# A change to a kernel

A Trainium2 kernel in raw Bass. Each change is traced through the code before it is run; then its result is given, and at the end why.

## The inputs

From the reference program:

~~~python
D_MODEL = 1024
BATCH = 1
SEQ = 512
DEPTH = 2
N_A = DEPTH // 2
N_B = DEPTH - N_A
N_VRES = max(N_A - 1, 0)
HEAD_DIM = 64
N_HEADS = D_MODEL // HEAD_DIM
D_FF = 4 * D_MODEL
DECAY_LORA = 64
AAA_LORA = 64
MV_LORA = 32
GATE_LORA = 160
Q_BLOCK = 128
N_MOD = 6
NORM_EPS = 1e-6
GN_EPS = 64e-5
L2_EPS = 1e-12
CTX_LEN = 256
GRID_W = 64
N_MIXERS = 2
EXPAND = 2
D_INNER = EXPAND * D_MODEL
MLSTM_HEADS = 4
MLSTM_HEAD_DIM = D_INNER // MLSTM_HEADS
CHUNK = 64
CONV_K = 3
FOURIER_GROUPS = 8
FOURIER_GROUP_DIM = D_INNER // FOURIER_GROUPS
N_MLSTM_LAYERS = (DEPTH + 1) // 2
N_FOURIER_LAYERS = DEPTH // 2
LAST_MLSTM = ((DEPTH - 1) // N_MIXERS) * N_MIXERS
EPS = 1e-6
H = MLSTM_HEADS
DH = MLSTM_HEAD_DIM
_drawn_inputs = setup_inputs
def setup_inputs(seed=0):
    out = dict(first_inputs(seed))
    for name, value in second_inputs(seed + 1).items():
        if name != "x":
            out[name + "_2"] = value
    return out
def setup_inputs(seed=0):
    import zlib
    import numpy as np
    out = dict(_drawn_inputs(seed))
    spreads = {}
    factors = {'rw_w1': 8.0,
     'rw_w2': 8.0,
     'rw_kk': 3.925,
     'rw_ka': 3.745,
     'rw_lnw': 4.175,
     'rw_lnb': 6.234,
     'kv_norm_g': 8.0,
     'kv_mod_b': 8.0,
     'kv_kg': 8.0,
     'fx_qg': 8.0,
     'm_conv_b_2': 2.97,
     'm_b_i_2': 8.0}
    for name, (base, spread) in spreads.items():
        noise = np.random.default_rng([zlib.crc32(name.encode()), seed]).standard_normal(out[name].shape)
        drawn = base * np.exp(spread * noise) if base else spread * noise
        out[name] = __import__('jax').numpy.asarray(drawn.astype(out[name].dtype))
    for name, factor in factors.items():
        out[name] = (out[name] * factor).astype(out[name].dtype)
    return out
~~~

## The kernel

This version passes the check below. Parts that the changes do not touch are left out, as marked.

~~~python
from contextlib import ExitStack
import numpy as np
import concourse.bass as bass
from concourse import mybir
F32 = mybir.dt.float32
F32R = mybir.dt.float32r
ACT = mybir.ActivationFunctionType
ALU = mybir.AluOpType
AX = mybir.AxisListType
ds = bass.ds
P = 128
T = 512
D = 1024
KT = D // P
TX = 256
TA = TX + T
# ... lines 17 to 19 left out
CH = 64
# ... lines 21 to 46 left out
        up, down = x["mlp_up"][i], x["mlp_down"][i]
# ... lines 48 to 131 left out
    same = i[:, None] // 64 == i[None] // 64
# ... lines 133 to 189 left out
        at = 0
# ... lines 191 to 204 left out
    def up(self, sem):
        self.made[sem] = self.made.get(sem, 0) + 1
        self.latest = sem
        return sem, 1
# ... lines 209 to 218 left out
    def need(self, sem, k=1):
        self.took[sem] = self.took.get(sem, 0) + k
        return sem, self.book.base.get(sem, 0) + self.took[sem]
# ... lines 222 to 255 left out
    def sem(self, name):
        if name not in self.sems:
            self.sems[name] = self.ctx.enter_context(self.nc.semaphore(name))
        return self.sems[name]
# ... lines 260 to 280 left out
def program(nc, A, out, plan, vat, cat):
    ctx = ExitStack()
    with ctx:
        book = Book(nc, ctx)
        PE, AC, VE, GP, SP = book.engines
        sem = book.sem
        signal = book.flag
        def fixed(name, shape, dt=F32):
            return ctx.enter_context(nc.sbuf_tensor(name, shape, dt))
# ... lines 290 to 311 left out
        def tiles(name, at, n=None, dt=F32, shape=None):
            shape = shape or [P, n, T]
            words = int(np.prod(shape[1:]))
            assert at * T + words <= NT * T, (name, at, words, NT)
            if name not in named:
                named[name] = nc.alloc_sbuf_tensor_at(name, shape, dt, offset=off0 + at * 2048)
            return named[name]
        ps = ctx.enter_context(nc.psum_tensor("ps", [P, 8, 512], F32))
# ... lines 320 to 325 left out
        ident, ones, head = C("ident"), C("ones"), C("head")
        raws = [kind for kind, _, n in plan for _ in range(n)]
        source, firsts, at = [], {}, {"split": 0, "made": 0}
# ... lines 329 to 374 left out
        def split_weights(pool, upto):
            upto = min(upto, n_split)
            while sent["pool"] < upto:
                q = r = sent["pool"]
                n = 1 if q < SPL or q - SPL < turn["done"] else upto - q
                def one(k, i):
# ... lines 381 to 386 left out
                    pool.tensor_tensor(wlo[:, s], wraw[:, f], whi[:, s].bitcast(F32),
                                       ALU.subtract).then_inc(w_split, 1)
# ... lines 389 to 405 left out
        def block_of(e, q, i, xhi, xlo, nk, width, tokens=((0, T),), k0=0, first=True, final=True, m0=0, mn=None,
                     open_bank=None, tell=True, bank_free=None, tile_ready=None):
            s = q % SPL
            turn["begun"] = max(turn["begun"], q + 1)
            wh = whi[:, s, :nk * width].rearrange("p (k c) -> p k c", k=nk)
            wl = wlo[:, s, :nk * width].rearrange("p (k c) -> p k c", k=nk)
            e.wait_ge(w_split, q + i + 1)
            told = not tell
            for m in range(width // P if mn is None else mn):
                for a, (t0, nt) in enumerate(tokens):
                    if open_bank is None or first:
                        b = turn["acc"] % turn["banks"]
                        turn["acc"] += 1
                        for w in (bank_free() if bank_free else PE.again(acc_free[b])):
                            e.wait_ge(*w)
                        if open_bank is not None:
                            open_bank[m] = b
                    else:
                        b = open_bank[m]
                    mc = slice((m0 + m) * P, (m0 + m + 1) * P)
                    for k in range(nk):
                        if tile_ready and m == 0 and a == 0:
                            e.wait_ge(*tile_ready(k))
                        passes = ((wh, xhi), (wh, xlo), (wl, xhi))
                        for j, (w, x) in enumerate(passes):
                            o = e.matmul(ps[:, b, :nt], w[:, k, mc], x[:, k0 + k, t0:t0 + nt],
                                         start=first and k == 0 and j == 0,
                                         stop=final and k == nk - 1 and j == 2)
                            if not told:
                                o.then_inc(w_used, 1)
                                told = True
                    if final:
                        o.then_inc(*PE.up(acc_ready))
        def block_by_tile(e, q, xhi, xlo, tile_ready, tokens=((0, T),), bank_free=None):
# ... lines 440 to 451 left out
            for k in range(KT):
                for w in tile_ready(k):
                    e.wait_ge(*w)
                for a, (m, t0, nt, b) in enumerate(accs):
# ... lines 456 to 461 left out
                    if k == KT - 1:
                        o.then_inc(*PE.up(acc_ready))
        def tokens_of(e, q, i, xhi, xlo, nk=8, width=256):
# ... lines 465 to 468 left out
            for t in range(T // P):
# ... lines 470 to 480 left out
                o.then_inc(*PE.up(acc_ready))
# ... lines 482 to 496 left out
        def square(e, k, src, squared, summed, ring=None):
# ... lines 498 to 506 left out
        def root(e, rooted, at=7):
# ... lines 508 to 517 left out
        def norm_of_x(gain, shift, fresh=True):
# ... lines 519 to 531 left out
            def on_dve(e):
# ... lines 533 to 535 left out
                for k in range(KT + 1):
# ... lines 537 to 541 left out
                    if k:
                        e.wait_ge(*rounded.at(k))
                        e.scalar_tensor_tensor(hl[:, k - 1], ps[:, 4 + (k - 1) % 3], shift(k - 1),
                                               hh[:, k - 1].bitcast(F32), ALU.add, ALU.subtract).then_inc(*parted.inc())
# ... lines 546 to 674 left out
        with nc.Block() as block:
# ... lines 676 to 683 left out
            decays, decayed, step = signal("decays_made"), signal("tile_decayed"), signal("own_step")
# ... lines 685 to 757 left out
            def _(dve):
# ... lines 759 to 768 left out
                def mix_low(n):
                    j, k = mixes[n]
                    dve.wait_ge(*mix_high.at(n + 1))
                    dve.tensor_tensor(mix_to[j][1][:, k], ps[:, 5 + n % 2], mix_to[j][0][:, k].bitcast(F32),
                                      ALU.subtract).then_inc(*mix_ready.inc())
# ... lines 774 to 782 left out
                def hidden_low(n, x, lo, hi):
                    dve.wait_ge(*hid_high.at(n + 1))
                    dve.tensor_tensor(lo, x, hi.bitcast(F32), ALU.subtract).then_inc(*hid_ready.inc())
                def stepped(o):
                    o.then_inc(*step.inc())
# ... lines 788 to 791 left out
                def inverse_lengths(j):
# ... lines 793 to 796 left out
                    dve.wait_ge(*step.at(n))
                    dve.reciprocal(part(kk_inv[:, 1]), part(kk_inv[:, 0])).then_inc(*kk_inverted.inc())
                def decay(g):
# ... lines 800 to 818 left out
                    dve.wait_ge(*step.at(n))
                    m = stepped(dve.tensor_tensor(ps[:, 5], ps[:, 5], ax, ALU.mult))
                    dve.wait_ge(*step.at(m))
# ... lines 822 to 857 left out
            def _(act):
# ... lines 859 to 879 left out
                def read_out(dst, func, bias=0.0, rows=slice(0, P)):
                    b = bank()
                    act.wait_ge(*AC.need(acc_ready))
                    act.activation(dst, ps[rows, b], func, bias=bias).then_inc(*AC.up(acc_free[b]))
# ... lines 884 to 963 left out
        d_blk, d_inv, d_turn = (nc.dram_tensor(n, (2, P, 1024), F32, kind="Internal").ap()
# ... lines 965 to 1011 left out
        before = {name: order[i - 7][0] for i, (name, _) in enumerate(order) if i >= 7}
# ... lines 1013 to 1082 left out
        with nc.Block() as block:
# ... lines 1084 to 1113 left out
            def project_tensor(pe):
# ... lines 1115 to 1119 left out
                pe.wait_ge(*PE.need(sem("x_ready"), KT))
# ... lines 1121 to 1142 left out
            def project_vector(dve):
# ... lines 1144 to 1153 left out
                for k in range(KT + 1):
# ... lines 1155 to 1161 left out
                    if k:
                        dve.wait_ge(*VE.need(sem("rounded")))
                        dve.tensor_tensor(hl[:, k - 1], yg[:, (k - 1) % 2], hh[:, k - 1].bitcast(F32),
                                          ALU.subtract).then_inc(*VE.up(sem("x_ready")))
# ... lines 1166 to 1189 left out
            def _(sp):
# ... lines 1191 to 1193 left out
                def blocks_out(hf):
                    sp.wait_ge(*by_dve.at(nth["GB", 4 * hf + 3, 1][1]))
                    src = arena[:, A_t(4 * hf):A_t(4 * hf) + 4].rearrange("p a (i t) -> p (a i) t", t=CH)
                    for q in range(4):
                        dst = d_blk[hf, 32 * q:32 * q + 32].rearrange("i (s t) -> s i t", t=32)
                        sp.dma_start(dst, src[32 * q:32 * q + 32, :, 32 * (q % 2):32 * (q % 2) + 32]).then_inc(*blk_out.dma())
# ... lines 1200 to 1202 left out
                def inverse_back(hf):
# ... lines 1204 to 1209 left out
                    dst = arena[:, A_t(4 * hf):A_t(4 * hf) + 4].rearrange("p a (i t) -> p (a i) t", t=CH)
                    for q in range(4):
                        src = d_inv[hf, 32 * q:32 * q + 32].rearrange("i (s t) -> s i t", t=32)
                        sp.dma_start(dst[32 * q:32 * q + 32, :, 32 * (q % 2):32 * (q % 2) + 32], src).then_inc(*inv_in.dma())
# ... lines 1214 to 1252 left out
            def _(pe):
# ... lines 1254 to 1344 left out
                def corrected(p):
                    begin(("FG", p, 0), ("FG", p, 1), after=(("T12", p // 2),))
                    step = AT_t(p) - AV_t(p)
# ... lines 1348 to 1356 left out
                def transfer(p):
                    begin(("EP", p, 0), ("EP", p, 1), after=(("FG", p, 0), ("FG", p, 1)))
                    step = BT_t(p) - RB_t(p)
# ... lines 1360 to 1476 left out
            def _(act):
# ... lines 1478 to 1480 left out
                def copied(unit, dst):
                    act.activation(dst, source(unit), ACT.Copy).then_inc(*by_act.inc())
# ... lines 1483 to 1552 left out
            def _(dve):
# ... lines 1554 to 1566 left out
                def masked(unit, planes):
                    h = unit[2]
                    src = source(unit).rearrange("p (c a t) -> p c a t", a=2, t=CH)
                    dst = planes.rearrange("p a (c h t) -> p c a h t", h=2, t=CH)[:, :, :, h]
                    mask = C("mrec").rearrange("p (b a t) -> p b a t", b=1, a=2).broadcast_to([P, 4, 2, CH])
                    taken(dve.tensor_tensor(dst, src, mask, ALU.mult))
                def front(p):
                    step = RB_t(p) - A_t(p)
# ... lines 1575 to 1682 left out
        def mlp_phase(layer, gain_no, context=False):
# ... lines 1684 to 1686 left out
            with nc.Block() as block:
# ... lines 1688 to 1841 left out
                def _(dve):
                    def up_tile(n):
# ... lines 1844 to 1846 left out
                        dve.tensor_tensor(midl[n // KT % 2][:, n % KT], rsq[:, n % 4],
                                          midh[n // KT % 2][:, n % KT].bitcast(F32), ALU.subtract).then_inc(*mid_low.inc())
# ... lines 1849 to 1900 left out
        with nc.Block() as block:
# ... lines 1902 to 1941 left out
            def _(dve):
# ... lines 1943 to 1949 left out
                dve.tensor_tensor(f16[:, 2], f16[:, 2], f16[:, 1], ALU.subtract).then_inc(*VE.up(chain))
# ... lines 1951 to 1971 left out
        sums = fixed("sums", [P, 4, 2, 4])
# ... lines 1973 to 1975 left out
        with nc.Block() as block:
# ... lines 1977 to 2005 left out
            def _(pe):
                made = [0]
                def bank_free():
# ... lines 2009 to 2190 left out
            def _(dve):
                def low_of(j):
                    dve.wait_ge(*root_high.at(j + 1))
                    dve.tensor_tensor(rms_split[LOW, j], lengths[j][:], rms_split[:16, j].bitcast(F32), ALU.subtract).then_inc(*rows_made.inc())
# ... lines 2195 to 2223 left out
                def part(i):
                    dve.wait_ge(*rounded.at(i + 1))
                    dve.tensor_tensor(ol[:, i], otile[:], oh[:, i].bitcast(F32), ALU.subtract).then_inc(*parted.inc())
# ... lines 2227 to 2265 left out
        h2h, h2l = (tiles(n, a, dt=F32R, shape=[P, KT, TA]) for n, a in (("h2h", 8), ("h2l", 20)))
        LAT = slice(TX, TA)
# ... lines 2268 to 2284 left out
        spans = ((0, TX), (TX, T))
# ... lines 2286 to 2289 left out
        for h in range(HM):
# ... lines 2291 to 2295 left out
            for i, n in enumerate(score_order(h)):
                order += [("s", h, n)] + [("v", HM - 1, i)] * (h == HM - 2)
        place = {what: j for j, what in enumerate(order)}
        parted_tiles = [what for what in order if what[0] == "q"]
        low_place = {what: j for j, what in enumerate(parted_tiles)}
        read_place = {what: j for j, what in enumerate(
            w for w in order if w not in low_place and w[:2] != ("v", HM - 1))}
        phase_start()
        with nc.Block() as block:
# ... lines 2305 to 2324 left out
            CX = slice(0, TX)
            def h_of(n):
                what, k = h_items[n]
                if what == "ctx":
                    return ctx_sb[:, k], coef[:, 6, k:k + 1], ps[:, 6, :TX], ada0[:, 1, k:k + 1], k, CX, TX
                return x_sb[:, k], lat_gain[:, k:k + 1], ps[:, 7], ada0[:, 0, k:k + 1], k, LAT, T
# ... lines 2331 to 2337 left out
            def _(sp):
                sp.wait_ge(*x_final.at(KT))
                sp.dma_start(d_keep, x_sb[:]).then_inc(*x_kept.dma())
                load_weights(sp, firsts["qk0"][0])
# ... lines 2342 to 2346 left out
            def _(pool):
                def low(h, m):
                    pool.wait_ge(*xc_high(h, m))
                    pool.tensor_tensor(xcl[:, m], xcs[m], xch[:, m].bitcast(F32),
                                       ALU.subtract).then_inc(*GP.up(sem("xc_ready")))
                split_weights(pool, firsts["xm1"][1] + 1)
                low(0, 0)
                low(0, 1)
                split_weights(pool, firsts["xm1"][1] + 2)
                low(0, 2)
                split_weights(pool, firsts["qk0"][1] + 1)
                low(0, 3)
                split_weights(pool, firsts["qk3"][1] + 1)
                split_weights(pool, ahead(*names)[1])
            @block.tensor
            def _(pe):
                made = [0]
                def bank_free():
                    made[0] += 1
                    return [taken(*order[made[0] - 1 - NACC])] if made[0] > NACC else []
                def tile_bank():
                    b = turn["acc"] % turn["banks"]
                    turn["acc"] += 1
                    for w in bank_free():
                        pe.wait_ge(*w)
                    return b
                def turn_values(h, n):
                    b = tile_bank()
                    for m in range(4):
                        o = pe.transpose(ps[:, b, P * m:P * m + P], xms[h % 2][:, m, P * n:P * n + P], ident)
                    o.then_inc(*PE.up(acc_ready))
                def xm_of(h):
                    if h == 0:
                        block_by_tile(pe, firsts["xm0"][1], h2h, h2l, h_ready, tokens=spans, bank_free=bank_free)
                        block_of(pe, firsts["xm0"][1] + 1, 0, h2h, h2l, KT, 256, tokens=spans, bank_free=bank_free)
                        return
                    for m in range(4):
                        block_of(pe, firsts[f"xm{h}"][1] + m // 2, 0, h2h, h2l, KT, 256, tokens=spans, m0=m % 2, mn=1,
                                 tell=m % 2 == 0, bank_free=bank_free)
# ... lines 2386 to 2390 left out
                for to, sp_, of in ((7, spread2, stat2[:, 2]), (6, spread, stat[:, 1])):
# ... lines 2392 to 2394 left out
                    for t in range(4):
                        o = pe.matmul(ps[:, to, P * t:P * t + P], of[:, t:t + 1].broadcast_to([P, P]), ident, start=True, stop=True)
# ... lines 2397 to 2399 left out
                for h in range(HM):
# ... lines 2401 to 2403 left out
                    if h < HM - 1:
                        pe.wait_ge(*PE.need(sem("xc_ready"), 4))
                    qb = firsts[f"qk{h}"][1]
                    qk_hi, qk_lo = (w[:, qb % SPL].rearrange("p (k c) -> p k c", k=4) for w in (whi, wlo))
                    pe.wait_ge(w_split, qb + 1)
                    for m in range(4):
                        b = tile_bank()
                        for k in range(4):
                            if h == HM - 1 and m == 0:
                                pe.wait_ge(*last_low[0].at(k + 1))
                            for j, (w, x) in enumerate(((qk_hi, xch), (qk_hi, xcl), (qk_lo, xch))):
                                o = pe.matmul(ps[:, b], w[:, k, P * m:P * m + P], x[:, k, LAT], start=k == 0 and j == 0,
# ... lines 2416 to 2418 left out
                        o.then_inc(*PE.up(acc_ready))
# ... lines 2420 to 2425 left out
                    for b, (t0, nt_) in zip((4, 5), spans):
                        for j, src in enumerate((xm, xch, xcl)):
# ... lines 2428 to 2434 left out
                    for i, s in enumerate(score_order(h)):
                        b = tile_bank()
                        for m in range(4):
                            for j, (x, q) in enumerate(((xch, qh), (xch, ql), (xcl, qh))):
                                o = pe.matmul(ps[:, b], x[:, m, P * s:P * s + P], q[:, m], start=m == 0 and j == 0,
                                              stop=m == 3 and j == 2)
                        o.then_inc(*PE.up(acc_ready))
# ... lines 2442 to 2444 left out
            def _(act):
                def read_out(dst, n, **kw):
                    b = bank()
                    act.wait_ge(*AC.need(acc_ready))
                    act.activation(dst, ps[:, b, :n], ACT.Copy, **kw).then_inc(*AC.up(acc_taken))
# ... lines 2450 to 2452 left out
                def silu(h, m):
# ... lines 2454 to 2456 left out
                    act.dma_start(d_x[h, :, m], xcs[m][:, LAT]).then_inc(*AC.up16(sem(f"skip_sent{m}")))
                def high_x(m, part=slice(0, TA)):
# ... lines 2459 to 2467 left out
                def high_of(dst):
                    b = bank()
                    act.wait_ge(*AC.need(acc_ready))
                    act.activation(dst, ps[:, b].rearrange("p (k c) -> p k c", c=P), ACT.Copy).then_inc(*high_made.inc())
                def round_h(n):
                    src, gain, norm, shift, k, part, width = h_of(n)
                    act.wait_ge(*scaled.at(n + 1))
                    act.activation(h2h[:, k, part], ps[:, 4 + n % 2, :width], ACT.Identity, bias=shift).then_inc(*rounded.inc())
# ... lines 2476 to 2492 left out
                for h in range(HM):
# ... lines 2494 to 2512 left out
                    for i, s in enumerate(score_order(h)):
                        read_out(ssb[:, s], T, scale=KS)
                        if h == HM - 2:
# ... lines 2516 to 2519 left out
                            if i == 3:
                                for m in range(4):
                                    high_x(m, LAT)
# ... lines 2523 to 2533 left out
            def _(dve):
# ... lines 2535 to 2540 left out
                def part_h(n):
                    src, gain, norm, shift, k, part, width = h_of(n)
                    dve.wait_ge(*rounded.at(n + 1))
                    dve.scalar_tensor_tensor(h2l[:, k, part], ps[:, 4 + n % 2, :width], shift, h2h[:, k, part].bitcast(F32),
                                             ALU.add, ALU.subtract).then_inc(*parted.inc())
# ... lines 2546 to 2572 left out
                conv_acc = ps[:, 6:8].rearrange("p b t -> p (b t)")[:, :TA]
                def conv(h, m, beside=None):
# ... lines 2575 to 2584 left out
                    def add(kh, kw, dst, src):
                        dve.wait_ge(*VE.last())
                        dve.scalar_tensor_tensor(dst, src, w(kh, kw), dst, ALU.mult, ALU.add).then_inc(*VE.up(chain))
                    dve.tensor_scalar(y, z, w(1, 1), None, ALU.mult).then_inc(*VE.up(chain))
                    add(1, 0, y[:, 1:TX], z[:, 0:TX - 1])
                    add(1, 2, y[:, 0:TX - 1], z[:, 1:TX])
                    yr = y[:, LAT].rearrange("p (r c) -> p r c", c=64)
                    zr = z[:, LAT].rearrange("p (r c) -> p r c", c=64)
                    for tap, (kh, kw) in enumerate((a, b) for a in range(3) for b in range(3) if (a, b) != (1, 1)):
# ... lines 2594 to 2612 left out
                def last_lows(j, part):
                    for m in range(4):
                        dve.wait_ge(*xc_high(HM - 1 + j, m))
                        dve.tensor_tensor(xcl[:, m, part], xcs[m][:, part], xch[:, m, part].bitcast(F32),
                                          ALU.subtract).then_inc(*last_low[j].inc())
                def low(h, m):
                    dve.wait_ge(*xc_high(h, m))
                    dve.tensor_tensor(xcl[:, m], xcs[m], xch[:, m].bitcast(F32),
                                      ALU.subtract).then_inc(*VE.up(sem("xc_ready")))
                def low_of(what, h, n):
# ... lines 2623 to 2627 left out
                    dve.tensor_tensor(lo, ps[:, place[what, h, n] % NACC].rearrange("p (k c) -> p k c", c=P), hi.bitcast(F32),
                                      ALU.subtract).then_inc(*low_made.inc())
                for m in range(4):
                    conv(0, m)
                for h in range(HM):
# ... lines 2633 to 2640 left out
                    else:
# ... lines 2642 to 2644 left out
                        last_lows(0, LAT)
                        for n in range(4, 6):
                            value_sum(h, n)
                            value_read(h, n)
                        last_lows(1, CX)
                        for n in range(4):
                            low_of("q", h, n)
                    dve.wait_ge(*gates_made.at(h + 1))
                    dve.tensor_tensor(gacc[:, :TX], gacc[:, :TX], ps[:, 4, :TX], ALU.add).then_inc(*VE.up(chain))
# ... lines 2654 to 2664 stand in the diff
        den_rows = tiles("den_rows", 34, shape=[P, T])
        sld, vld, pp = tiles("sld", 40, 6), tiles("vld", 46, 6), tiles("pp", 64, 6)
        sw = tiles("swf", 52, 6), tiles("swr", 58, 6)
        mb = tiles("mb", 32, 2)
        wt, hsq = tiles("wt", 4, 2), tiles("hsq", 38, 2)
        hb = tiles("hb0", 0, 4), tiles("hb1", 70, 4)
        o_out = tiles("o_out", 0, 4)
        d_o = nc.dram_tensor("d_o", (P, ET, T), F32, kind="Internal").ap()
        y_sb = tiles("y_sb", 32, 16)
        skip_sb = tiles("skip_sb", 48, 16)
# ... lines 2675 to 2682 left out
        def wide_out(e, name, y_low, squared, added, summed):
            def two_tiles(j):
                open_bank = {}
                for k in range(2):
                    if j == 0:
                        e.wait_ge(*y_low.at(KT * (k + 1)))
                    block_of(e, firsts[name][1] + 2 * j + k, 0, yh, yl, KT, 256, k0=KT * k, first=k == 0,
# ... lines 2690 to 2697 left out
        with nc.Block() as block:
# ... lines 2699 to 2707 left out
            def load_y(e, g):
                four = slice(4 * g, 4 * g + 4)
# ... lines 2710 to 2742 left out
            def _(pe):
                def spread(i, n):
                    if i and n == 0:
                        pe.wait_ge(*PE.need(sem("spread_taken"), 2))
                    rr = slice(32 * n, 32 * n + 4)
                    one = ident[rr, 32 * n + i:32 * n + i + 1].broadcast_to([4, P])
                    pe.matmul(ps[:, 6 + n], one, nmax[rr], start=True, stop=True).then_inc(*PE.up(sem("spread")))
                def sums(i, some):
                    for s, d in some:
                        t0, t1 = region(d, s)
                        g = 64 * d + 32 * (s % 2)
                        pe.wait_ge(*PE.need(sem("sw_ready")))
                        o = pe.matmul(ps[g:g + 32, 4, t0:t1], ones[:, :32], sw[d][:, s, t0:t1], start=s < 2, stop=s >= 4)
                    o.then_inc(*PE.up(sem("den")))
                def den_columns():
                    pe.wait_ge(*PE.need(sem("den_rows_out")))
                    for t in range(4):
                        o = pe.matmul(ps[:, 5, 2 * t:2 * t + 2], den_rows[:, P * t:P * t + P], C("half"), start=True, stop=True)
                    o.then_inc(*PE.up(sem("den_turned")))
                def spread_inverse():
                    pe.wait_ge(*PE.need(sem("divisors")))
                    for d in range(2):
                        for t in range(4):
                            o = pe.matmul(ps[:, 5 - d, P * t:P * t + P], den_col[:, 2, t, d:d + 1].broadcast_to([P, P]), ident,
                                          start=True, stop=True)
                    o.then_inc(*PE.up(sem("inverse_spread")))
                def square_sum_of(m, bank_):
                    pe.wait_ge(*PE.need(sem("h_squared")))
# ... lines 2771 to 2773 left out
                    o.then_inc(*PE.up(sem("h_square_used")))
                def spread_dev(bank_):
                    pe.wait_ge(*PE.need(sem("dev_inverse")))
                    for t in range(4):
                        o = pe.matmul(ps[:, bank_, P * t:P * t + P], stat[:, 1, t:t + 1].broadcast_to([P, P]), ident,
                                      start=True, stop=True)
                    o.then_inc(*PE.up(sem("dev_spread")))
                def values(m, first=0, last=6):
                    if first == 0:
                        pe.wait_ge(*PE.need(sem(f"v_in{m}"), 16))
                    for s in range(first, last):
                        if m == 0:
                            pe.wait_ge(*PE.need(sem("p_ready2")))
                        o = pe.matmul(ps[:, m], vld[:, s, P * m:P * m + P], pp[:, s], start=s == 0, stop=s == 5)
                        if m == 3 and s < 5:
                            o.then_inc(*PE.up(sem("p_used")))
                    if last == 6:
                        o.then_inc(*PE.up(sem("h_done")))
                made = [0]
                def o_bank():
                    made[0] += 1
                    return [o_read.at(made[0] - NACC)] if made[0] > NACC else []
                for b, (t0, nt_) in zip((6, 7), spans):
                    pe.matmul(ps[:, b, :nt_], C("gates"), gacc[:, t0:t0 + nt_], start=True, stop=True).then_inc(*gates_summed.inc())
                for j in range(8):
                    block_of(pe, firsts["o"][1] + j, 0, h2h, h2l, KT, 256, tokens=((TX, T),), bank_free=o_bank)
                    if j == 4:
# ... lines 2801 to 2811 stand in the diff
                    if j == 6:
                        sums(0, parts)
                for i in range(HM):
                    more = i + 1 < HM
                    if i == 0:
                        den_columns()
                        spread(1, 0)
                        spread(1, 1)
                        pe.wait_ge(*o_read.at(ET))
                        spread_inverse()
                    for s in range(6):
                        values(0, s, s + 1)
                        if i and 1 <= s < 5:
                            square_sum_of(s - 1, 3)
                    if i:
                        spread_dev(3)
                    values(1)
                    values(2)
                    if more:
                        sums(i + 1, parts)
                    if i:
                        pe.wait_ge(*PE.need(sem("h_normed")))
                    values(3, 0, 2)
                    if more:
                        den_columns()
                    values(3, 2, 4)
                    if more:
                        spread_inverse()
# ... lines 2840 to 2843 left out
                    if not more:
                        pe.wait_ge(*PE.need(sem("h_taken"), 4 * HM))
                        block_of(pe, firsts["z"][1], 0, h2h, h2l, KT, 256, tokens=((TX, T),))
                        for m in range(4):
                            square_sum_of(m, 4)
                q = firsts["z"][1] + 1
                block_of(pe, q, 0, h2h, h2l, KT, 256, tokens=((TX, T),), mn=1)
                spread_dev(4)
                block_of(pe, q, 0, h2h, h2l, KT, 256, tokens=((TX, T),), m0=1, mn=1, tell=False)
                linear(pe, "z", h2h, h2l, part=(2, 8), tokens=((TX, T),))
                wide_out(pe, "mo", y_low, squared, added, summed)
            @block.scalar
            def _(act):
# ... lines 2857 to 2859 left out
                def exps(i, a, b):
                    for n in range(a, b):
# ... lines 2862 to 2867 left out
                        if s >= 2:
                            diag = slice(P * (s - 2), P * (s - 1))
# ... lines 2870 to 2873 left out
                        if t1 > t0:
                            o = act.activation(wt[:, n % 2, t0:t1], mb[:, d, t0:t1], ACT.Exp, bias=gcol[:, d, s, i:i + 1])
# ... lines 2876 to 2882 left out
                def magnitudes():
                    act.wait_ge(*AC.need(sem("den_turned")))
                    act.activation(den_col[:, 0].rearrange("p t d -> p (t d)"), ps[:, 5, :8],
                                   ACT.Abs).then_inc(*AC.up(sem("den_abs")))
# ... lines 2887 to 2897 left out
                def keep_o(n):
                    r = n % 4
                    act.wait_ge(*AC.need(acc_ready))
                    if n >= 4:
                        act.wait_ge(*o_kept[r].at(16 * (n // 4)))
                    act.activation(o_out[:, r], ps[:, r], ACT.Sigmoid).then_inc(*o_read.inc())
                    act.wait_ge(*o_read.at(n + 1))
                    act.dma_start(d_o[:, n], o_out[:, r]).then_inc(*o_kept[r].dma())
                act.wait_ge(*AC.need(sem("gz_ready"), 2))
                act.activation(gl[:], gz[:], ACT.Abs).then_inc(*AC.up(sem("gl")))
                act.wait_ge(*AC.last())
                act.activation(gl[:], gl[:], ACT.Exp, scale=-1.0).then_inc(*AC.up(sem("gl")))
                act.wait_ge(*AC.last())
                act.activation(gl[:], gl[:], ACT.Ln, bias=1.0).then_inc(*AC.up(sem("gl")))
                for n in range(10):
                    keep_o(n)
                spread_taken(0)
                spread_taken(1)
                act.wait_ge(*AC.need(sem("gcol_ready")))
                act.activation(floor[:].rearrange("p t d h -> p (t d h)"), gate_cols[:, 48:],
                               ACT.Exp).then_inc(*AC.up(sem("floor_ready")))
                act.wait_ge(sem("spread_taken"), book.base.get(sem("spread_taken"), 0) + 2)
                exps(0, 0, 12)
                for n in range(10, 14):
                    keep_o(n)
                den_read()
                for n in range(14, ET):
                    keep_o(n)
                magnitudes()
                for i in range(HM):
                    more = i + 1 < HM
                    if more:
                        act.wait_ge(*AC.need(sem("divisors")))
                        spread_taken(0)
                        spread_taken(1)
                        exps(i + 1, 0, 4)
                    result(i, 0)
                    if more:
                        exps(i + 1, 4, 12)
# ... lines 2937 to 2942 left out
                    if more:
                        magnitudes()
# ... lines 2945 to 2978 left out
            def _(dve):
                def step(o, s=None):
                    o.then_inc(*VE.up(s or sem("dve")))
                    dve.wait_ge(*VE.last())
                def weights(i):
                    dve.wait_ge(*VE.need(sem("spread_taken"), 2))
                    dve.wait_ge(*VE.need(sem("s_in"), 16))
                    def log_weight(n):
                        s, d = parts[n]
                        diag = slice(P * (s - 2), P * (s - 1))
                        dve.scalar_tensor_tensor(wt[:, n % 2, diag], mb[:, d, diag], gcol[:, d, s, i:i + 1],
                                                 C(("later", "causal")[d]), ALU.add, ALU.add).then_inc(*VE.up(sem("w_log")))
                    for n, (s, d) in enumerate(parts):
                        t0, t1 = region(d, s)
                        if n + 1 < len(parts) and parts[n + 1][0] >= 2:
                            log_weight(n + 1)
                        dve.wait_ge(*VE.need(sem("w_exp")))
                        step(dve.tensor_tensor(sw[d][:, s, t0:t1], wt[:, n % 2, t0:t1], sld[:, s, t0:t1], ALU.mult),
                             sem("sw_ready"))
                def divisors(i):
                    dve.wait_ge(*VE.need(sem("den_abs")))
                    if i == 0:
                        dve.wait_ge(*VE.need(sem("floor_ready")))
                    step(dve.tensor_tensor(den_col[:, 1], den_col[:, 0], floor[:, :, :, i], ALU.max))
                    step(dve.reciprocal(den_col[:, 2], den_col[:, 1]), sem("divisors"))
                def divided(last_values):
                    dve.wait_ge(*VE.need(sem("inverse_spread")))
                    em = [ps[:, 5 - d] for d in range(2)]
                    for s in range(6):
                        f0, r1 = region(0, s)[0], region(1, s)[1]
                        if last_values:
                            dve.wait_ge(*(VE.need(sem("p_used")) if s < 5 else VE.need(sem("h_done"), 4)))
                        step(dve.tensor_tensor(pp[:, s, f0:], sw[0][:, s, f0:], em[0][:, f0:], ALU.mult))
# ... lines 3012 to 3014 left out
                        step(dve.tensor_tensor(sw[1][:, s, f0:r1], sw[1][:, s, f0:r1], em[1][:, f0:r1], ALU.mult))
# ... lines 3016 to 3025 left out
                def ordered(dst, src, d, parts=((0, TX), (TX, TA))):
                    for a, b in parts:
                        view = src[:, a:b]
                        step(dve.tensor_copy(dst[:, a:b], view[:, ::-1] if d else view))
                for b, (t0, nt_) in zip((6, 7), spans):
                    dve.wait_ge(*gates_summed.at(b - 5))
# ... lines 3032 to 3052 stand in the diff
                step(dve.tensor_copy(gate_cols[:], ps[:, 5, :80]), sem("gcol_ready"))
                weights(0)
                divisors(0)
                for i in range(HM):
                    divided(i > 0)
                    if i:
                        normed(i - 1)
                    if i + 1 < HM:
                        weights(i + 1)
                        divisors(i + 1)
                normed(HM - 1)
                for i in range(4):
# ... lines 3065 to 3079 left out
                    for j in range(4):
                        n = 4 * i + j
                        dve.wait_ge(*VE.need(sem("y_high")))
                        dve.tensor_tensor(yl[:, n], ps[:, 4 + j], yh[:, n].bitcast(F32), ALU.subtract).then_inc(*y_low.inc())
# ... lines 3084 to 3092 left out
        with nc.Block() as block:
# ... lines 3094 to 3116 left out
            def _(pe):
                made = [0]
                def bank_free():
                    made[0] += 1
                    return [u_read.at(made[0] - NACC)] if made[0] > NACC else []
                def project(g):
                    if g == 0:
                        block_by_tile(pe, firsts["fu"][1], hh, hl, normed, bank_free=bank_free)
                        return
                    block_of(pe, firsts["fu"][1] + g, 0, hh, hl, KT, 256, bank_free=bank_free)
                def channels(g):
                    pe.wait_ge(*u_read.at(2 * g + 2))
                    for t in range(2):
# ... lines 3130 to 3132 left out
                        for at, to, cols in ((P * t, slice(0, P + 1), slice(0, P + 1)),
                                             (HC + (P - 1) * t, slice(P + 1, HC), slice(P + 1, HC))):
# ... lines 3135 to 3235 left out
            def _(dve):
                def fold(g):
                    for k in range(2):
# ... lines 3239 to 3245 left out
                        dve.tensor_tensor(u[:, HC:], ps[:, b, 1:2 * P], late, ALU.subtract).then_inc(*u_read.inc())
# ... lines 3247 to 3249 left out
                def positions(g):
                    dve.wait_ge(*sin_read.at(g + 1))
                    dve.wait_ge(*cos_done.at(g + 1))
                    for m, op in enumerate((ALU.add, ALU.subtract)):
# ... lines 3254 to 3267 left out
                for i in range(4):
# ... lines 3269 to 3272 left out
                    for j in range(4):
                        n = 4 * i + j
                        dve.wait_ge(*y_high.at(n + 1))
                        dve.tensor_tensor(yl[:, n], ps[:, 4 + j], yh[:, n].bitcast(F32), ALU.subtract).then_inc(*y_low.inc())
# ... lines 3277 to 3314 left out
~~~

## The check

Each version is built for the chip and then run in the instruction-level simulator with its race detector on. The run must end, and the outputs must be finite and agree with the reference within bounds. A version can fail by a data race, a semaphore race, a deadlock, NaN or inf, wrong values, a read of memory that it has not written, or a refusal by the build. The simulator fills memory that was never written with NaN and refuses most reads of bytes that still belong to an earlier tile.

## Change 1, to the kernel above

~~~diff
--- before.py
+++ after.py
@@ -2654,11 +2654,13 @@
                     dve.tensor_tensor(gacc[:, LAT], gacc[:, LAT], ps[:, 5],
                                       ALU.add).then_inc(*VE.up(sem("gates_read")))
         gz, gl = tiles("gz", 55, shape=[P, TA]), tiles("gl", 57, shape=[P, TA])
-        li, lf, bcum, gdir, mrun = (tiles(n, 59 + 3 * j, shape=[4, 2, TA]) for j, n in enumerate(
+        li, lf, bcum, gdir, mrun = (tiles(n, 59 + 3 * j, shape=[36, TA]) for j, n in enumerate(
             ("li", "lf", "bcum", "gdir", "mrun")))
-        one4 = tiles("one4", 38, shape=[4, TA])
-        gnat = tiles("gnat", 32, shape=[4, 2, TA])
-        nmax, nm = tiles("nmax", 35, shape=[36, T]), tiles("nm", 6, shape=[4, 2, T])
+        one36 = tiles("one36", 38, shape=[36, TA])
+        gnat = tiles("gnat", 32, shape=[36, TA])
+        nmax, nm = tiles("nmax", 35, shape=[36, T]), tiles("nm", 6, shape=[36, T])
+        def way(d):
+            return slice(32 * d, 32 * d + 4)
         gate_cols = fixed("gate_cols", [P, 80])
         gcol = gate_cols[:, :48].rearrange("p (d s h) -> p d s h", d=2, s=6)
         floor, den_col = fixed("floor", [P, 4, 2, 4]), fixed("den_col", [P, 3, 4, 2])
@@ -2801,11 +2803,11 @@
                         pe.wait_ge(*PE.need(sem("gate_rows"), 4))
                         for d in range(2):
                             for s in range(6):
-                                o = pe.transpose(ps[:, 5, 24 * d + 4 * s:24 * d + 4 * s + 4], gnat[:, d, P * s:P * s + P],
-                                                 ident[:4, :4])
+                                o = pe.transpose(ps[:, 5, 24 * d + 4 * s:24 * d + 4 * s + 4], gnat[way(d), P * s:P * s + P],
+                                                 ident[way(d), way(d)])
                             for t in range(4):
                                 c = 48 + 8 * t + 4 * d
-                                o = pe.transpose(ps[:, 5, c:c + 4], nm[:, d, P * t:P * t + P], ident[:4, :4])
+                                o = pe.transpose(ps[:, 5, c:c + 4], nm[way(d), P * t:P * t + P], ident[way(d), way(d)])
                         o.then_inc(*PE.up(sem("g_turned")))
                         spread(0, 0)
                         spread(0, 1)
@@ -3032,21 +3034,23 @@
                     o = dve.tensor_scalar(gz[:, t0:t0 + nt_], ps[:, b, :nt_], V("bif", 0), None, ALU.add)
                     o.then_inc(*VE.up(sem("gz_ready")))
                 dve.wait_ge(*VE.last())
-                dve.memset(one4[:], 1.0).then_inc(*VE.up(sem("dve")))
+                for tile_, value in ((one36, 1.0), (li, 0.0), (lf, 0.0)):
+                    dve.memset(tile_[:], value).then_inc(*VE.up(sem("dve")))
                 dve.wait_ge(*VE.need(sem("gl"), 3))
                 step(dve.tensor_scalar(gacc[:], gz[:], 0.0, None, ALU.min))
                 step(dve.tensor_tensor(gl[:], gacc[:], gl[:], ALU.subtract))
+                for d in range(2):
+                    ordered(li[way(d)], gz[64 * d:64 * d + 4], d)
+                    ordered(lf[way(d)], gl[64 * d + 32:64 * d + 36], d)
+                step(dve.tensor_tensor_scan(bcum[:], one36[:], lf[:], 0.0, ALU.mult, ALU.add))
                 dve.wait_ge(*all_sent("s_sent"))
+                step(dve.tensor_tensor(gdir[:], li[:], bcum[:], ALU.subtract))
+                step(dve.tensor_tensor_scan(mrun[:], gdir[:], gdir[:], 0.0, ALU.max, ALU.max))
+                step(dve.tensor_tensor(li[:], bcum[:], mrun[:], ALU.add))
                 for d in range(2):
-                    ordered(li[:, d], gz[64 * d:64 * d + 4], d)
-                    ordered(lf[:, d], gl[64 * d + 32:64 * d + 36], d)
-                    step(dve.tensor_tensor_scan(bcum[:, d], one4[:], lf[:, d], 0.0, ALU.mult, ALU.add))
-                    step(dve.tensor_tensor(gdir[:, d], li[:, d], bcum[:, d], ALU.subtract))
-                    step(dve.tensor_tensor_scan(mrun[:, d], gdir[:, d], gdir[:, d], 0.0, ALU.max, ALU.max))
-                    step(dve.tensor_tensor(li[:, d], bcum[:, d], mrun[:, d], ALU.add))
-                    ordered(gnat[:, d], gdir[:, d], d)
-                    for dst, src in ((nmax[32 * d:32 * d + 4], mrun), (nm[:, d], li)):
-                        view = src[:, d, LAT]
+                    ordered(gnat[way(d)], gdir[way(d)], d)
+                    for dst, src in ((nmax[way(d)], mrun), (nm[way(d)], li)):
+                        view = src[way(d), LAT]
                         step(dve.tensor_scalar(dst, view[:, ::-1] if d else view, -1.0, None, ALU.mult),
                              sem("gate_rows"))
                 dve.wait_ge(*VE.need(sem("g_turned")))
~~~

### Trace

1. The diff, hunk by hunk.
- Hunk 1: `li, lf, bcum, gdir, mrun` go from [4, 2, TA] to [36, TA] at arena tiles 59, 62, 65, 68, 71. `one4` becomes `one36` [36, TA] at tile 38, `gnat` [36, TA] at 32, `nm` [36, T] at 6. `way(d)` gives partitions 0:4 or 32:36.
- Hunk 2: the PE transposes into `ps[:, 5]` now read `gnat[way(d)]`, `nm[way(d)]` and `ident[way(d), way(d)]`.
- Hunk 3: DVE memsets `one36`, `li`, `lf`. The `ordered` copies into `li` and `lf` and the `bcum` scan move above `all_sent("s_sent")`. The scans and tensor ops run once over 36 partitions. `gnat`, `nmax` and `nm` are written per `way(d)`.

2. Space. Each tile is 2048 bytes per partition. A [36, 768] fp32 tensor takes 3072 bytes, half the old 6144. So `li` covers 59 to 60.5, `lf` 62 to 63.5, `bcum` 65 to 66.5, `gdir` 68 to 69.5, `mrun` 71 to 72.5. `one36` stays at 38 to 39.5, `gnat` covers 32 to 33.5 and `nm` is tile 6 alone. No byte range grows. The partition range grows from 0:4 to 0:36, so any alias on partitions 4:36 now counts.

3. Are partitions 4:32 read unwritten? `one36`, `li` and `lf` are memset whole. The scan `bcum[:]` reads `one36[:]` and `lf[:]` and gives 0 on rows 4:32. `gdir = li - bcum` is 0 there, and so are `mrun` and the new `li`. `gnat` and `nm` are written only on `way(0)` and `way(1)`, and the transposes read only those rows. `nmax[way(d)]` equals the old `32 * d:32 * d + 4`. Every printed read has a writer under its own name.

4. Are the memsets ordered on DVE? They carry `then_inc(*VE.up(sem("dve")))` with no wait directly after. The first copy into `li[way(0)]` is a write after the memset of `li`. Between them stand `step(tensor_scalar(gacc...))` and `step(tensor_tensor(gl...))`. Each `step` increments `sem("dve")` and waits `VE.last()`. If the count stood at c, the memsets bring it to c+1, c+2 and c+3, and the first step waits for c+4, which includes all three. That wait also covers the scan's read of `one36`. Every later op in the chain is a `step`, so the read-after-write pairs are closed. The two extra increments are booked by `up`, so no constant shifts.

5. Operand partitions on DVE. For d = 0: `li[0:4]` from `gz[0:4]` and `lf[0:4]` from `gl[32:36]`. For d = 1: `li[32:36]` from `gz[64:68]` and `lf[32:36]` from `gl[96:100]`. All starts are 0, 32, 64 or 96, each copy has one source, and each covers 4 partitions. The two-input ops all start at partition 0, so the different-quadrant rule is not touched. A scan runs per partition along the free dimension, so rows 32:36 give what `[:, 1]` gave before, and the values agree.

6. The moved wait: which bytes does it guard? The writes above `dve.wait_ge(*all_sent("s_sent"))` now include the memsets of `li` and `lf`, their copies, and `bcum`, that is tiles 59 to 60.5, 62 to 63.5 and 65 to 66.5. The wait still precedes `gdir` (68), `mrun` (71), `gnat`, `nmax` and `nm`. The previous phase fills `ssb[:, s]` by `read_out`, and `s_sent` by its name counts DMAs out of it. The definition of `ssb`, its tile offset and `all_sent` are left out, so this overlap cannot be formed from the printed lines.

7. Same-phase aliases of those tiles. `swr` covers 58 to 64 and overlaps `li` and `lf`. `pp` covers 64 to 70 and overlaps `bcum` and `gdir`. Both are written by DVE in `weights(0)` and `divided`. These come after `VE.need(sem("g_turned"))` and the stepped chain, so the gate tiles are finished by then. `hsq` at 38 and `mb` at 32 alias `one36` and `gnat`. `mb` follows `spread(0, ·)`, which comes after the transposes in PE order, with `g_turned` on the last transpose. `nm` at tile 6 lies outside `wt` (4, 5) and `o_out` (0 to 3). The printed aliases add nothing new.

8. The semaphore `gate_rows`. It is incremented twice per d, so four times in all, and PE waits `PE.need(sem("gate_rows"), 4)`. The `gnat` copies are stepped before each of those increments. The fourth increment therefore implies both `gnat` halves and both `nm` halves are written.

9. Transpose operands. For d = 1 the data `gnat[32:36, 128 columns]` and `ident[32:36, 32:36]` both start at partition 32. That is a 4×4 identity block, in row tile 32. The output is `ps[:, 5, c:c+4]` on 128 partitions. Both operands share a start partition, as the tile-position rule asks. `spread` shows that a K = 4 operand at partition 32 builds.

10. Do two row tiles now write one bank together? The loop issues twenty transposes back to back.
- d = 0, row tile 0: s = 0..5 write columns 0:4 through 20:24, and t = 0..3 write 48:52, 56:60, 64:68 and 72:76.
- d = 1, row tile 32: s = 0 writes 24:28, on to 44:48, then 52:56 through 76:80.

All twenty go to bank 5, on all four quadrants. No wait stands between the last d = 0 transpose (72:76) and the first d = 1 transpose (24:28). Only the final `o` has `then_inc(*PE.up(sem("g_turned")))`.

Before the change every transpose used `ident[:4, :4]`, which is one row tile, and queue order was enough. The Trainium skill, PSUM — Partial Sum Buffer, states that different row tiles may not access one bank at the same time and that software has to synchronise them. It records error 1004 at four or more fp32 columns per matmul, and disjoint columns do not help. The Trainium skill, TensorE: Matmul & The Clock Gate, says matmuls in different row groups run concurrently, starting about 4 ns apart. In-order start and end therefore does not separate them. `spread` sends its two row tiles to banks `6 + n`, whereas these four-column writes share bank 5. This is an unordered pair of PSUM writes in one bank × quadrant.

11. Neighbours after the loop. `spread(0, 0)` is row tile 0 into bank 6 and `spread(0, 1)` is row tile 32 into bank 7, so neither touches bank 5. The DVE read `tensor_copy(gate_cols[:], ps[:, 5, :80])` waits for `g_turned`. The column layout is unchanged: 48 for `gcol` and 32 for `floor`.

12. Weighing. Space, initialisation, semaphore counts and values close. The moved `s_sent` wait cannot be decided from the printed lines. If it hides an overlap, that would be an earlier race of the same kind. The fault shown by printed lines is step 10. On every schedule, row tile 0 and row tile 32 write bank 5 back to back with no semaphore between them. The forecast is a PSUM bank conflict, reported as a data race at the first d = 1 transpose.

Verdict before the run: it fails with a data race (chance of passing: 33 in 100).

### Result

The version failed with a data race.

~~~text
PsumBankConflict: PSUM bank conflict (core 0): PE WRITE(ps) and the earlier PE WRITE(ps) both use PSUM bank 5, partitions 0-31, and nothing orders them: the earlier instruction is PE instruction #9658 and engine PE is only synchronized with PE instructions through #9553. PSUM collision: two Tensor Engine matmuls from different row tiles (stationary operands at SBUF partitions 0 and 32, tiling mode 32x128) write the same PSUM bank quadrant (partitions 0-127 and 0-127) without ordering. The PE array runs different row tiles of one tiling mode concurrently; on trn2 this is NRT error 1004 (PSUM_COLLISION) at 4 or more fp32 columns per matmul and silently wrong sums at 1-2 columns.
Prior Instruction I-16120 :  PE Matmult out=[dt.float32@ps_set+2632:[[4096, 128], [1, 4]]] in=[dt.float32@con_sb_set:[[1651, 4], [1, 4]], dt.float32@nm_15658_set+384:[[512, 4], [1, 128]]] start_tensor_calc=True stop_tensor_calc=True is_transpose=True tile_size=(32, 128) tile_position=(0, 0) 
Current Instruction I-16121 :  PE Matmult out=[dt.float32@ps_set+2584:[[4096, 128], [1, 4]]] in=[dt.float32@con_sb_set+52864:[[1651, 4], [1, 4]], dt.float32@gnat_15656_set+24576:[[768, 4], [1, 128]]] start_tensor_calc=True stop_tensor_calc=True is_transpose=True tile_size=(32, 128) tile_position=(32, 0) 
~~~

## Trying a fix

Step 10 found it: #9658 is the last `nm` transpose of d = 0, row tile 0, and I-16121 is the first `gnat[way(1)]` one, row tile 32, both in bank 5. A repair can order the halves on completion; a counted `g_turned` per half keeps the layout.

~~~diff
--- before.py
+++ after.py
@@ -2803,4 +2803,6 @@
                         pe.wait_ge(*PE.need(sem("gate_rows"), 4))
                         for d in range(2):
+                            if d:
+                                pe.wait_ge(*PE.need(sem("g_turned")))
                             for s in range(6):
                                 o = pe.transpose(ps[:, 5, 24 * d + 4 * s:24 * d + 4 * s + 4], gnat[way(d), P * s:P * s + P],
@@ -2809,5 +2811,5 @@
                                 c = 48 + 8 * t + 4 * d
                                 o = pe.transpose(ps[:, 5, c:c + 4], nm[way(d), P * t:P * t + P], ident[way(d), way(d)])
-                        o.then_inc(*PE.up(sem("g_turned")))
+                            o.then_inc(*PE.up(sem("g_turned")))
                         spread(0, 0)
                         spread(0, 1)
@@ -3054,5 +3056,5 @@
                         step(dve.tensor_scalar(dst, view[:, ::-1] if d else view, -1.0, None, ALU.mult),
                              sem("gate_rows"))
-                dve.wait_ge(*VE.need(sem("g_turned")))
+                dve.wait_ge(*VE.need(sem("g_turned"), 2))
                 step(dve.tensor_copy(gate_cols[:], ps[:, 5, :80]), sem("gcol_ready"))
                 weights(0)
~~~

PE now waits for the completion of the last row-tile-0 transpose before the first one in row tile 32, so bank 5 never has both. The second increment follows that wait, and DVE counts both before it reads `ps[:, 5, :80]`. No space changes. The risks are a left-out user of `g_turned`, and the moved `s_sent` wait; the run reached the transposes behind those DVE writes without a report, which weighs for passing. Chance of passing: 88 in 100.

The patched version passed the check.

The run confirms the completion wait between the two halves and the count of two that DVE takes; the patched version was not run on a chip. The patch cures the fault: row tile 32 starts after row tile 0 has finished in bank 5. It gives up the overlap of the two halves. A second bank for d = 1, if one is free there, would keep it, but `tensor_copy(gate_cols[:], ps[:, 5, :80])` would then have to change.

## Why change 1 failed

The Trainium skill, PSUM — Partial Sum Buffer, gives the rule: different row tiles may not write one bank at the same time, and software must synchronise them. Before the change `ident[:4, :4]` kept all the transposes in one row tile, where PE queue order was enough. A chip would be harmed too (not run): that page records error 1004 at four or more fp32 columns per matmul, and these write four.

The trace in hindsight. Step 10 decided it, and its pair of column ranges holds, as do the 3072-byte footprints of step 2 and the four `gate_rows` increments of step 8.

Step 6 rested on left-out lines (`ssb`, `all_sent`) and stayed open. The patched version leaves the moved `all_sent("s_sent")` wait where the change put it and passes, so the check finds no race there; the left-out lines still do not show why. Step 4 took `VE.last()` from its name, its body being left out. Step 7 placed the writes of `mb` and `hsq` without their printed writers, and it passed over three printed aliases: `hb1` (tiles 70 to 74, over `mrun`), `y_sb` (32 to 48) and `skip_sb` (48 to 64). Step 9's operand legality is settled: the kernel built with tile position (32, 0).

To carry over. When a change moves matmul or transpose operands to another start partition, list each instruction's row tile and PSUM bank. Two row tiles of one tiling mode that write one bank × quadrant need a wait or an explicit drain between them, even at disjoint columns; separate banks or quadrants, or one row tile for both, avoid the pair.
